# A change to a kernel

A Trainium2 kernel in Tile. Each change is traced through the code before it is run; then its result is given, and at the end why.

## The inputs

From the reference program:

~~~python
D_MODEL = 1024
BATCH = 1
SEQ = 1024
DEPTH = 1
N_META = 16
GRID_W = 64
HEAD_DIM = 64
N_Q_HEADS = 8
N_KV_HEADS = 2
GQA_GROUP = N_Q_HEADS // N_KV_HEADS
ATTN_WIDTH = N_Q_HEADS * HEAD_DIM
KV_WIDTH = N_KV_HEADS * HEAD_DIM
FOURIER_GROUPS = 8
FOURIER_GROUP_DIM = 64
FOURIER_WIDTH = FOURIER_GROUPS * FOURIER_GROUP_DIM
MIX_WIDTH = FOURIER_WIDTH + ATTN_WIDTH
IN_WIDTH = 2 * FOURIER_WIDTH + ATTN_WIDTH + 2 * KV_WIDTH + ATTN_WIDTH
SPLIT_POINTS = (FOURIER_WIDTH, 2 * FOURIER_WIDTH, 2 * FOURIER_WIDTH + ATTN_WIDTH,
                2 * FOURIER_WIDTH + ATTN_WIDTH + KV_WIDTH,
                2 * FOURIER_WIDTH + ATTN_WIDTH + 2 * KV_WIDTH)
Q_BLOCK = 128
ROPE_THETA = 10000.0
AXIS_ROT_DIM = HEAD_DIM // 2
AXIS_N_FREQ = AXIS_ROT_DIM // 2
EPS = 1e-6
PLE_DIM = 256
D_MIX = D_MODEL
RET_HEADS = 4
RET_HEAD_DIM = 128
RET_WIDTH = RET_HEADS * RET_HEAD_DIM
RET_CHUNK = 128
MLA_HEADS = 8
MLA_NOPE_DIM = 64
MLA_ROPE_DIM = 32
MLA_V_DIM = 64
MLA_Q_LORA = 384
def setup_inputs(seed=0):
    out = dict(first_inputs(seed))
    for name, value in second_inputs(seed + 1).items():
        if name != "x":
            out[name + "_2"] = value
    return out
def setup_inputs(seed=0):
    import zlib
    import numpy as np
    out = dict(_drawn_inputs(seed))
    spreads = {}
    factors = {'b_fmix': 3.725,
     'q_norm_g': 8.0,
     'k_norm_g': 8.0,
     'mla_q_norm_2': 7.703,
     'mla_kv_norm_2': 5.123,
     'ple_norm_2': 3.581,
     'b_ple_gate_2': 8.0,
     'ret_gn_w_2': 8.0}
    for name, (base, spread) in spreads.items():
        noise = np.random.default_rng([zlib.crc32(name.encode()), seed]).standard_normal(out[name].shape)
        drawn = base * np.exp(spread * noise) if base else spread * noise
        out[name] = __import__('jax').numpy.asarray(drawn.astype(out[name].dtype))
    for name, factor in factors.items():
        out[name] = (out[name] * factor).astype(out[name].dtype)
    return out
~~~

## The kernel

This version passes the check below. Parts that the changes do not touch are left out, as marked.

~~~python
# ... lines 1 to 3 stand in the diff
import concourse.bass as bass
from concourse import mybir
from concourse.masks import make_identity
F32 = mybir.dt.float32
F32R = mybir.dt.float32r
BF16 = mybir.dt.bfloat16
I32 = mybir.dt.int32
AF = mybir.ActivationFunctionType
ALU = mybir.AluOpType
AX = mybir.AxisListType
PSUM = bass.MemoryType.PSUM
DRAM = bass.MemoryType.DRAM
P = 128
D = 1024
S = 1024
NT = 8
META = 16
L = S + META
EPS = 1e-6
G_CHUNK = [math.exp(P * math.log(1.0 - 2.0 ** (-5.0 - h))) for h in range(4)]
TWO_PI = float(np.nextafter(np.float32(2 * math.pi), np.float32(0)))
def _turn_pieces(n):
    digits = 1591549430918953357688837633725143620344596457404564487476673440588967976342265351
    x = digits * (1 << 200) // 10 ** len(str(digits))
    out, pos = [], 200
    for _ in range(n):
        sh = max(x.bit_length() - 12, 0)
        top = x >> sh
        out.append(float(top) * 2.0 ** (sh - pos))
        x -= top << sh
    return out
TURN = _turn_pieces(6)
def as32(ap):
    return ap.bitcast(F32)
class Ctx:
    def __init__(self, tc, a, out, dbg):
        self.tc, self.nc, self.a, self.out, self.dbg = tc, tc.nc, a, out, dbg
    def setup(self, ctx):
        tc, nc = self.tc, self.nc
        self.cst = ctx.enter_context(tc.tile_pool(name="cst", bufs=1))
        self.dram = ctx.enter_context(tc.tile_pool(name="dram", bufs=1, space=DRAM))
        self.act = ctx.enter_context(tc.tile_pool(name="act", bufs=1, reuse_waits="tile"))
# ... lines 46 to 61 left out
        rows, m = ss.shape
# ... lines 63 to 68 left out
        rows = x.shape[0]
# ... lines 70 to 73 left out
    def transpose_split(self, src, rows, nk, psum, put):
        nc = self.nc
        for k0 in range(0, nk, 4):
            n = min(4, nk - k0)
            pt = psum.tile([P, 4, P], F32, tag="tr", name="pt")
# ... lines 79 to 85 left out
            nc.scalar.copy(out=hi, in_=pt[:, :n, :rows])
            nc.vector.tensor_sub(out=lo, in0=pt[:, :n, :rows], in1=as32(hi))
    def load_split(self, pool, src, k, c, bufs=2, tag="w"):
        nc = self.nc
        st = pool.tile([P, k, c], F32, tag=tag + "s", name="wst", bufs=2)
        nc.sync.dma_start(out=st, in_=src)
        return self.split(pool, st, k, c, bufs, tag)
# ... lines 93 to 103 left out
    def split(self, pool, st, k, c, bufs, tag="w"):
# ... lines 105 to 107 left out
        fs, fh, fl = (t.rearrange("p k c -> p (k c)") for t in (st, wh, wl))
        n = k * c
        for o in range(0, n, 1024):
            e = min(o + 1024, n)
            nc.scalar.copy(out=fh[:, o:e], in_=fs[:, o:e])
        for o in range(0, n, 512):
            e = min(o + 512, n)
            nc.gpsimd.tensor_sub(out=fl[:, o:e], in0=fs[:, o:e], in1=as32(fh[:, o:e]))
        return wh, wl
    def mm3(self, ps, sh, sl, mh, ml, first, last):
# ... lines 118 to 120 left out
        nc.tensor.matmul(ps, sl, mh, start=False, stop=last)
# ... lines 122 to 124 left out
def block_one(cx, xnT_out):
    tc, nc, a, dbg = cx.tc, cx.nc, cx.a, cx.dbg
    w_in = a["w_in"][0]
    with ExitStack() as es:
        UT = [cx.act_pair("ua"), cx.act_pair("ub")]
        right = es.enter_context(tc.tile_pool(name="b1r", bufs=1, side="right", reuse_waits="tile"))
        um = right.tile([P, 2, 8, META], F32R, name="um")
        agate = right.tile([P, 4, S], F32, name="agate")
# ... lines 133 to 137 left out
        with tc.tile_pool(name="p0", bufs=2, side="right", reuse_waits="tile") as xp, \
                tc.tile_pool(name="p0p", bufs=1, space=PSUM) as pp:
            gbc = xp.tile([P, D], F32, name="gbc", bufs=1)
            nc.scalar.dma_start(out=gbc, in_=a["norm_g"][0].partition_broadcast(P))
            for t in list(range(NT)) + [NT]:
                rows = P if t < NT else META
# ... lines 144 to 149 left out
                rs = cx.sumsq_rstd(xt, xn, xp, D)
                nc.vector.scalar_tensor_tensor(
                    out=xn, in0=xt, scalar=rs, in1=gbc[:rows], op0=ALU.mult, op1=ALU.mult
# ... lines 153 to 159 left out
        with tc.tile_pool(name="pe", bufs=1, side="right", reuse_waits="tile") as sp, \
                tc.tile_pool(name="pep", bufs=1, space=PSUM) as pp:
            ple_embed(cx, sp, pp)
            sincos_tables(cx, sp, cx.scd)
        with tc.tile_pool(name="p1w", bufs=1, reuse_waits="tile") as wp, \
                tc.tile_pool(name="p1", bufs=1, side="right", reuse_waits="tile") as sp, \
                tc.tile_pool(name="p1p", bufs=1, space=PSUM) as pp:
# ... lines 167 to 175 left out
            for pr in range(4):
                wh, wl = cx.load_split(wp, w_view(w_in, pr * P, (pr + 1) * P), 8, P)
                fT = sp.tile([P, L], F32, name="fT", bufs=1)
                for half in range(2):
# ... lines 180 to 182 left out
                    nc.scalar.copy(out=fT[:, META + half * 512:META + half * 512 + 512], in_=ps)
                ps = pp.tile([P, 512], F32, tag="mm", name="ps", bufs=3)
                for k in range(8):
                    cx.mm3(ps[:, :META], wh[:, k], wl[:, k], um[:, 0, k], um[:, 1, k], k == 0, k == 7)
                nc.scalar.copy(out=fT[:, :META], in_=ps[:, :META])
# ... lines 188 to 214 left out
                nc.scalar.copy(out=cw.rearrange("p a b -> p (a b)"), in_=ps[:, :256])
                z = sp.tile([87, 12, P], F32, name="z", bufs=1)
                for s in range(4):
                    ps = pp.tile([P, 512], F32, tag="mm", name="ps", bufs=3)
                    for kt in range(3):
                        nc.tensor.matmul(
                            ps[:87, kt * P:(kt + 1) * P],
                            eo[:, s, kt * 87:(kt + 1) * 87],
# ... lines 223 to 226 left out
                    nc.scalar.copy(
# ... lines 228 to 230 left out
                for s in (2, 3, 0, 1):
                    ps = pp.tile([P, 512], F32, tag="dft", name="dps", bufs=4)
                    for kt in range(3):
                        nc.tensor.matmul(
                            ps[:, :261], z[:, 3 * s + kt], tab[:, s, kt], start=(kt == 0), stop=(kt == 2)
# ... lines 236 to 239 left out
                nc.scalar.copy(out=bs[:, 0], in_=be)
                nc.scalar.copy(out=bs[:, 1], in_=bo)
# ... lines 242 to 255 left out
                for half in range(2):
                    hi, lo = mixF[0][half][:, pr], mixF[1][half][:, pr]
                    ys = y[:, half * 512:half * 512 + 512]
                    nc.scalar.copy(out=hi, in_=ys)
                    nc.vector.tensor_sub(out=lo, in0=ys, in1=as32(hi))
            for pr in range(4):
                gh, gl = cx.load_split(wp, w_view(w_in, 1792 + pr * P, 1792 + (pr + 1) * P), 8, P)
                for half in range(2):
# ... lines 264 to 266 left out
                    nc.scalar.activation(
                        out=agate[:, pr, half * 512:half * 512 + 512], in_=ps, func=AF.Silu
                    )
        right = es.enter_context(tc.tile_pool(name="b1q", bufs=1, side="right", reuse_waits="tile"))
        qf = right.tile([P, NT, 512], F32, name="qf")
        v2 = right.tile([P, NT + 1, 2, P], F32R, name="v2")
        ks = [right.tile([P, L], F32R, name=f"ks{j}") for j in range(2)]
        kl = [right.tile([65, L], F32R, name=f"kl{j}") for j in range(2)]
        with tc.tile_pool(name="p1bw", bufs=1, reuse_waits="tile") as wp, \
                tc.tile_pool(name="p1b", bufs=1, side="right", reuse_waits="tile") as sp, \
                tc.tile_pool(name="p1bp", bufs=1, space=PSUM) as pp:
# ... lines 278 to 310 left out
            def chunk(c0):
                W = [cx.load_split(wp, w_view(w_in, c0, c0 + 256, 4 * j, 4 * j + 4), 4, 256, 3)
                     for j in range(2)]
                def run(t):
                    rows = P if t < NT else META
                    ps = pp.tile([P, 256], F32, tag="mm", name="ps", bufs=5)[:rows]
                    for k in range(8):
                        if t < NT:
                            c = (t % 4) * P
                            sh, sl = u_hi(k, t // 4)[:, c:c + P], u_lo(k, t // 4)[:, c:c + P]
                        else:
                            sh, sl = um[:, 0, k], um[:, 1, k]
                        cx.mm3(ps, sh, sl, W[k // 4][0][:, k % 4], W[k // 4][1][:, k % 4], k == 0, k == 7)
# ... lines 324 to 326 left out
            kf = sp.tile([P, NT + 1, P], F32, name="kf")
            for j in range(2):
                nc.gpsimd.memset(as32(kl[j][64:65]), 1.0)
            for t in range(NT + 1):
                rows, ps = run(t)
                rope_norm(
                    ps[:, :P].rearrange("p (h d) -> p h d", h=2), tabs["k"], t, rows, 2,
                    kf[:rows, t].rearrange("p (h d) -> p h d", h=2),
                )
                pv = ps[:, P:].rearrange("p (h d) -> p h d", h=2)
                nc.scalar.copy(out=v2[:rows, t, :, 0:64], in_=pv)
                nc.vector.tensor_sub(
                    out=v2[:rows, t, :, 64:], in0=pv, in1=as32(v2[:rows, t, :, 0:64])
                )
            for t0 in (0, 4, 8):
                n = min(4, NT + 1 - t0)
                w = 512 if t0 < 8 else META
                pt = pp.tile([P, 512], F32, tag="tr", name="ptk", bufs=2)
                for i in range(n):
                    rows = P if t0 + i < NT else META
                    nc.tensor.transpose(
                        pt[:, i * P:i * P + rows], kf[:rows, t0 + i], cx.ident[:rows, :rows]
                    )
                sl = slice(t0 * P, t0 * P + w)
                for j in range(2):
                    r, o = 64 * j, 64 - 64 * j
                    nc.scalar.copy(out=ks[j][r:r + 64, sl], in_=pt[r:r + 64, :w])
                    nc.vector.tensor_copy(out=ks[j][o:o + 64, sl], in_=as32(ks[j][r:r + 64, sl]))
                    nc.vector.tensor_sub(
                        out=kl[j][0:64, sl], in0=pt[r:r + 64, :w], in1=as32(ks[j][r:r + 64, sl])
                    )
            for c in range(2):
                run = chunk(1024 + 256 * c)
                for t in range(NT):
                    rows, ps = run(t)
                    rope_norm(
                        ps.rearrange("p (h d) -> p h d", h=4), tabs["q"], t, rows, 4,
                        qf[:, t, 256 * c:256 * c + 256].rearrange("p (h d) -> p h d", h=4),
                    )
        mixA = cx.act_pair("ma")
        with tc.tile_pool(name="p2", bufs=1, reuse_waits="tile") as sp, \
                tc.tile_pool(name="p2p", bufs=1, space=PSUM) as pp:
            zc = [sp.tile([P, NT, 65], F32, name=f"zc{i}") for i in range(2)]
# ... lines 370 to 379 stand in the diff
                    for i in range(4):
                        nc.tensor.transpose(
                            pt[:64, i * P:(i + 1) * P], qf[:, half * 4 + i, h * 64:(h + 1) * 64], cx.ident
# ... lines 383 to 393 stand in the diff
                    nc.tensor.matmul(
# ... lines 395 to 400 stand in the diff
                        nc.tensor.matmul(
                            mx[:, j], qb[0:64, t * P:(t + 1) * P], ks[kv][0:64, j * 512:j * 512 + 512],
                            start=True, stop=True,
                        )
# ... lines 405 to 410 stand in the diff
                )
                for half in range(2):
                    pc = pp.tile([P, 512], F32, tag="tr", name="pc", bufs=1)
# ... lines 414 to 455 stand in the diff
            tc.tile_pool(name="p3", bufs=1, side="right", reuse_waits="tile") as sp, \
            tc.tile_pool(name="p3p", bufs=1, space=PSUM) as pp:
        W = [cx.load_split(wp, w_view(w_out, 0, D, 2 * j, 2 * j + 2), 2, D, bufs=4) for j in range(4)]
        gf = sp.tile([P, D], F32, name="gf")
        nc.scalar.dma_start(out=gf, in_=a["final_g"].partition_broadcast(P))
        gm = sp.tile([P, D], F32, name="gm")
        nc.scalar.dma_start(out=gm, in_=a["pre_mix_norm_2"][0].partition_broadcast(P))
        for t in range(NT):
            half, c = t // 4, (t % 4) * P
            hx = sp.tile([P, D], F32, name="hx", bufs=3)
            nc.sync.dma_start(out=hx, in_=a["x"][0, t * P:(t + 1) * P])
            for n in range(2):
                ns = slice(n * 512, n * 512 + 512)
                ps = pp.tile([P, 512], F32, tag="mm", name="ps", bufs=4)
                for k in range(8):
                    m = mix[k // 4]
                    cx.mm3(
                        ps, m[0][half][:, k % 4, c:c + P], m[1][half][:, k % 4, c:c + P],
                        W[k // 2][0][:, k % 2, ns], W[k // 2][1][:, k % 2, ns], k == 0, k == 7,
                    )
                nc.vector.tensor_add(out=hx[:, ns], in0=ps, in1=hx[:, ns])
            x1 = sp.tile([P, D], F32, name="x1", bufs=2)
            rs = cx.sumsq_rstd(hx, x1, sp, D)
            nc.vector.scalar_tensor_tensor(out=x1, in0=hx, scalar=rs, in1=gf, op0=ALU.mult, op1=ALU.mult)
            nc.scalar.dma_start(out=cx.x1d[t * P:(t + 1) * P], in_=x1)
            xn = hx
            rs = cx.sumsq_rstd(x1, xn, sp, D)
            nc.vector.scalar_tensor_tensor(out=xn, in0=x1, scalar=rs, in1=gm, op0=ALU.mult, op1=ALU.mult)
            cx.alloc_half(xnT_out, t, "xn")
            def put(k0, n):
                return tuple(xnT_out[k0 // 4][p][half][:, :, c:c + P] for p in range(2))
            cx.transpose_split(xn, P, 8, pp_tr(pp), put)
def sincos_tables(cx, pool, sc):
    nc, a = cx.nc, cx.a
    n = NT * 80
    pi = pool.tile([P, NT], I32, name="posi")
    nc.scalar.dma_start(out=pi, in_=a["positions_2"][0].rearrange("(t p) -> p t", p=P))
    pf = pool.tile([P, NT], F32, name="posf")
    nc.vector.tensor_copy(out=pf, in_=pi)
    inv = pool.tile([P, 80], F32, name="inv")
    nc.scalar.dma_start(out=inv, in_=a["c_inv"].partition_broadcast(P))
    ang = pool.tile([P, NT, 80], F32, name="ang")
    nc.vector.tensor_mul(
        out=ang, in0=pf[:, :, None].to_broadcast([P, NT, 80]),
        in1=inv[:, None, :].to_broadcast([P, NT, 80]),
    )
    ang = ang.rearrange("p t f -> p (t f)")
    ah = pool.tile([P, n], F32R, name="angh")
    nc.vector.tensor_copy(out=ah, in_=ang)
    nc.vector.tensor_sub(out=ang, in0=ang, in1=as32(ah))
    acc = pool.tile([P, n], F32, name="turn")
    ki = pool.tile([P, n], I32, name="ki")
    fr = pool.tile([P, n], F32, name="fr")
    first = True
    for c in TURN:
        for part in (as32(ah), ang):
            nc.vector.tensor_scalar(out=ki, in0=part, scalar1=c, scalar2=None, op0=ALU.mult)
            nc.vector.scalar_tensor_tensor(
                out=acc if first else fr, in0=part, scalar=c, in1=ki, op0=ALU.mult, op1=ALU.subtract
            )
            if not first:
                nc.vector.tensor_add(out=acc, in0=acc, in1=fr)
            first = False
    for i in range(2):
        tb = fr
        nc.vector.tensor_scalar(
            out=tb, in0=acc, scalar1=0.25 if i == 0 else 0.0, scalar2=None, op0=ALU.add
        )
        kr = pool.tile([P, n], F32, name="kr")
        nc.vector.tensor_scalar(out=kr, in0=tb, scalar1=12582912.0, scalar2=None, op0=ALU.add)
        nc.vector.tensor_scalar(out=kr, in0=kr, scalar1=-12582912.0, scalar2=None, op0=ALU.add)
        nc.vector.tensor_sub(out=kr, in0=tb, in1=kr)
        nc.scalar.activation(out=kr, in_=kr, func=AF.Sin, scale=TWO_PI)
        nc.sync.dma_start(out=sc[:, i].rearrange("p t f -> p (t f)"), in_=kr)
def retention(cx, xnT, mixR, sc):
# ... lines 531 to 537 stand in the diff
        nc.gpsimd.tensor_scalar(
            out=cs[:, 2], in0=cs[:, 1], scalar1=-1.0, scalar2=None, op0=ALU.mult
        )
        dm = sp.tile([P, 4, P], F32, name="dm", bufs=1)
        nc.scalar.dma_start(out=dm, in_=a["c_decay"])
        dv = sp.tile([P, 4, 3], F32, name="dv", bufs=1)
        nc.scalar.dma_start(out=dv, in_=a["c_decay_cols"])
        gn = sp.tile([P, 4], F32, name="gn", bufs=1)
        nc.scalar.dma_start(out=gn, in_=a["ret_gn_w_2"][0].rearrange("(h p) -> p h", p=P))
        for h in range(4):
            W = []
            for j in range(2):
                st = wp.tile([P, 4, 4, P], F32, tag="ws", name="wst", bufs=2)
                for q in range(4):
                    nc.sync.dma_start(
                        out=st[:, :, q], in_=w_view(w, 512 * q + P * h, 512 * q + P * h + P, 4 * j, 4 * j + 4)
                    )
                W.append(cx.split(wp, st.rearrange("p k q c -> p k (q c)"), 4, 512, 3))
            R = None
            for t in range(NT):
                half, c = t // 4, (t % 4) * P
                ps = pp.tile([P, 4, P], F32, tag="mm", name="ps", bufs=3)
                pf = ps.rearrange("p q c -> p (q c)")
                for k in range(8):
                    x = xnT[k // 4]
                    cx.mm3(
                        pf, x[0][half][:, k % 4, c:c + P], x[1][half][:, k % 4, c:c + P],
                        W[k // 4][0][:, k % 4], W[k // 4][1][:, k % 4], k == 0, k == 7,
                    )
                sg = sp.tile([P, P], F32, name="sg")
                nc.scalar.activation(out=sg, in_=ps[:, 3], func=AF.Silu)
                v = sp.tile([P, P], F32, name="v")
                nc.scalar.copy(out=v, in_=ps[:, 2])
                x4 = ps[:, 0:2].rearrange("p q (a f) -> p q a f", a=2)
                t1 = sp.tile([P, 2, 2, 64], F32, name="t1")
                t2 = sp.tile([P, 2, 2, 64], F32, name="t2")
                nc.vector.tensor_mul(
# ... lines 575 to 589 left out
                pt = pp.tile([P, 2, P], F32, tag="tr", name="pt", bufs=1)
# ... lines 591 to 593 left out
                nc.scalar.copy(out=qkT, in_=pt)
# ... lines 595 to 602 left out
                if t < NT - 1:
                    nc.tensor.matmul(pu[:, 1], kz, v, start=True, stop=True)
                    Rn = sp.tile([P, P], F32, name="R")
                    if t == 0:
                        nc.scalar.copy(out=Rn, in_=pu[:, 1])
# ... lines 608 to 616 left out
                rs = sp.tile([P, 1], F32, name="rs")
                nc.gpsimd.tensor_scalar(
                    out=rs, in0=mv[:, 1:2], scalar1=dv[:, h, 2:3], scalar2=EPS, op0=ALU.mult, op1=ALU.add
                )
                nc.gpsimd.tensor_tensor(out=rs, in0=rs, in1=cx.mhalf[:, 0:1], op=ALU.pow)
                nc.gpsimd.tensor_mul(out=rs, in0=rs, in1=dv[:, h, 1:2])
                y = sp.tile([P, P], F32, name="y")
                nc.vector.tensor_scalar(
                    out=y, in0=po, scalar1=mv[:, 0:1], scalar2=rs, op0=ALU.subtract, op1=ALU.mult
# ... lines 626 to 630 left out
                nc.scalar.activation(out=hi, in_=py, func=AF.Copy, scale=gn[:, h:h + 1])
                nc.vector.scalar_tensor_tensor(
                    out=lo, in0=py, scalar=gn[:, h:h + 1], in1=as32(hi), op0=ALU.mult, op1=ALU.subtract
# ... lines 634 to 643 left out
def mla_project(cx, xnT, sc, qd, kd, vd):
    tc, nc, a = cx.tc, cx.nc, cx.a
    w = a["w_in_2"][0]
    with tc.tile_pool(name="ct", bufs=1, side="right", reuse_waits="tile") as cp, \
            tc.tile_pool(name="cpp", bufs=1, space=PSUM) as pp:
# ... lines 649 to 651 left out
        with tc.tile_pool(name="lw", bufs=1, reuse_waits="tile") as wp, \
                tc.tile_pool(name="ls", bufs=2, side="right", reuse_waits="tile") as sp:
# ... lines 654 to 662 left out
            for t in range(NT):
# ... lines 664 to 673 left out
                nc.scalar.copy(out=ct.rearrange("p (n c) -> p n c", n=2), in_=ps[:, :, :336])
                cn = sp.tile([P, 640], F32, name="cn")
                for i, (o, n) in enumerate(((0, 384), (384, 256))):
                    rs = cx.sumsq_rstd(ct[:, o:o + n], cn[:, o:o + n], sp, n)
                    nc.vector.scalar_tensor_tensor(
                        out=cn[:, o:o + n], in0=ct[:, o:o + n], scalar=rs, in1=g[:, o:o + n],
# ... lines 680 to 689 left out
            for half in range(2):
                kT = sp.tile([32, 512], F32, name="kT", bufs=1)
                pt = pp.tile([P, 4, P], F32, tag="tr", name="pt", bufs=2)
                for i in range(4):
                    nc.tensor.transpose(pt[:32, i], kr[:, 4 * half + i], cx.ident)
                nc.scalar.copy(out=kT, in_=pt[:32].rearrange("p a b -> p (a b)"))
                nc.sync.dma_start(out=kd[512:544, half * 512:half * 512 + 512], in_=kT)
        with tc.tile_pool(name="uw", bufs=1, reuse_waits="tile") as wp, \
                tc.tile_pool(name="us", bufs=2, side="right", reuse_waits="tile") as sp:
            wk_, wv_ = (a["w_ukv_2"][0].rearrange("(k p) (h j d) -> j p k h d", p=P, j=2, d=64)[j] for j in range(2))
            def load_kv(src):
                st = wp.tile([P, 2, 8, 64], F32, tag="us", name="ust", bufs=2)
                for k in range(2):
                    nc.sync.dma_start(out=st[:, k], in_=src[:, k])
                return cx.split(wp, st.rearrange("p k h d -> p k (h d)"), 2, 512, 2, tag="u")
            wk = load_kv(wk_)
            wv = load_kv(wv_)
            for pr in range(4):
                kt = sp.tile([P, S], F32, name="kt", bufs=1)
                for half in range(2):
                    hs = slice(half * 512, half * 512 + 512)
                    ps = pp.tile([P, 512], F32, tag="mm2", name="pk", bufs=2)
                    for k in range(2):
                        cs_ = slice(pr * P, pr * P + P)
# ... lines 714 to 717 left out
                    nc.scalar.copy(out=kt[:, hs], in_=ps)
                nc.sync.dma_start(out=kd[pr * P:pr * P + P], in_=kt)
            for t in range(NT):
                ts_ = slice(t * P, t * P + P)
                ps = pp.tile([P, 512], F32, tag="mm2", name="pv", bufs=2)
# ... lines 723 to 727 left out
                nc.scalar.copy(out=vt, in_=ps)
                nc.sync.dma_start(out=vd[:, t], in_=vt)
            for g in range(2):
                wq = cx.load_split(wp, w_view(a["w_uq_2"][0], 384 * g, 384 * g + 384), 3, 384, 1, tag="q")
                for th in range(2):
                    qs = sp.tile([P, 4, 384], F32, name="qs", bufs=2)
                    for i in range(4):
                        t = 4 * th + i
                        ts_ = slice(t * P, t * P + P)
# ... lines 737 to 742 left out
                        nc.scalar.copy(out=qs[:, i], in_=ps)
                    qv = qs.rearrange("p t (h d) -> p t h d", h=4)
                    tl = slice(4 * th, 4 * th + 4)
# ... lines 746 to 749 left out
                    nc.sync.dma_start(out=qd[:, tl, 384 * g:384 * g + 384], in_=qs)
def mla_attend(cx, mixM, qd, kd, vd):
    tc, nc, a = cx.tc, cx.nc, cx.a
    scale = 1.0 / math.sqrt(96.0)
    with tc.tile_pool(name="m", bufs=1, reuse_waits="tile") as sp, \
            tc.tile_pool(name="mp", bufs=1, space=PSUM) as pp:
        mk = sp.tile([P, 3, P], BF16, name="mk")
        mf = sp.tile([P, 3, P], F32, name="mf")
        nc.scalar.dma_start(out=mf, in_=a["c_mask"])
        nc.vector.tensor_copy(out=mk, in_=mf)
        idb = sp.tile([P, P], BF16, name="idb")
        nc.vector.tensor_copy(out=idb, in_=cx.ident)
        zc = [sp.tile([P, NT, 97], F32, name=f"zc{i}") for i in range(2)]
        for z in zc:
            nc.gpsimd.memset(z, 0.0)
        qp, ready = {}, {}
        def prep(h):
            if h % 2 == 0:
                qp[h // 2] = sp.tile([P, NT, 192], F32, name="qp", bufs=2)
                nc.sync.dma_start(out=qp[h // 2], in_=qd[:, :, 96 * h:96 * h + 192])
            q = qp[h // 2]
            kf = sp.tile([96, S], F32, name="kf", bufs=2)
            nc.sync.dma_start(out=kf[0:64], in_=kd[64 * h:64 * h + 64])
            nc.sync.dma_start(out=kf[64:96], in_=kd[512:544])
            vf = sp.tile([P, NT, 64], F32, name="vf", bufs=2)
            nc.sync.dma_start(out=vf, in_=vd[:, :, 64 * h:64 * h + 64])
            v2 = sp.tile([P, NT, P], F32R, name="v2", bufs=2)
            nc.scalar.copy(out=v2[:, :, 0:64], in_=vf)
            nc.gpsimd.tensor_sub(out=v2[:, :, 64:], in0=vf, in1=as32(v2[:, :, 0:64]))
            ks = cx.act.tile([P, 4, 512], F32R, tag="act", name="mks", bufs=12)
            ks = ks.rearrange("p (a b) c -> p a (b c)", a=2)
            kh, kl = ks[:, 0], ks[:, 1]
            nc.gpsimd.memset(as32(kh[96:97]), 1.0)
            for half in range(2):
                sl = slice(half * 512, half * 512 + 512)
                nc.scalar.copy(out=kh[:96, sl], in_=kf[:, sl])
                nc.gpsimd.tensor_sub(out=kl[:96, sl], in0=kf[:, sl], in1=as32(kh[:96, sl]))
# ... lines 787 to 792 stand in the diff
                pt = pp.tile([P, 512], F32, tag="tr", name="ptq", bufs=1)
                for i in range(4):
# ... lines 795 to 800 stand in the diff
                mx = pp.tile([P, 1024], F32, tag="mx", name="mx", bufs=1)
                for j in range(0, n, 512):
                    e = min(n, j + 512)
                    diag = e == n
                    nc.tensor.matmul(
                        mx[:, j:e], qh[:96, t * P:(t + 1) * P], kh[:96, j:e], start=True, stop=not diag
# ... lines 807 to 812 stand in the diff
                pc = pp.tile([P, 512], F32, tag="tr", name="pc", bufs=1)
# ... lines 814 to 858 stand in the diff
    for i in range(4):
        nc.tensor.matmul(
            pd[:, i:i + 1], acc[:, i * P:(i + 1) * P], cx.ones[:, 0:1], start=True, stop=True
        )
    r = 64 * (h % 2)
    o = 64 - r
    if h % 2 == 0:
        state[half] = (
            sp.tile([P, 4, 2], F32, tag="rc", name="rc", bufs=4),
            sp.tile([P, 512], F32, tag="ro", name="ro", bufs=3),
        )
    rc, ro = state[half]
    nc.vector.reciprocal(out=rc[:, :, h % 2], in_=pd)
    tmp = sp.tile([P, 512], F32, tag="tmp", name="tmp", bufs=1)
    nc.scalar.copy(out=tmp[r:r + 64], in_=pv[o:o + 64])
    nc.vector.tensor_add(out=ro[r:r + 64], in0=pv[r:r + 64], in1=tmp[r:r + 64])
    if h % 2 == 0:
        return
    rb = pp.tile([P, 512], F32, tag="tr", name="rb", bufs=1)
    rx = sp.tile([P, 4, 2, 64], F32, tag="rx", name="rx", bufs=1)
    nc.gpsimd.tensor_copy(out=rx, in_=rc[:, :, :, None].to_broadcast([P, 4, 2, 64]))
    for i in range(4):
        nc.tensor.matmul(
            rb[:, i * P:(i + 1) * P], rx[:, i].rearrange("p a b -> p (a b)"), cx.ident,
            start=True, stop=True,
        )
    gr = sp.tile([P, 512], F32, tag="gr", name="gr", bufs=1)
    if gate is None:
        nc.vector.tensor_mul(out=gr, in0=rb, in1=ro)
    else:
        nc.vector.tensor_mul(out=gr, in0=rb, in1=gate)
        nc.gpsimd.tensor_mul(out=gr, in0=gr, in1=ro)
    hi, lo = mix[0][half][:, h // 2], mix[1][half][:, h // 2]
    nc.scalar.copy(out=hi, in_=gr)
    nc.vector.tensor_sub(out=lo, in0=gr, in1=as32(hi))
def mixer_out(cx, mix, hnT):
    tc, nc, a = cx.tc, cx.nc, cx.a
    with tc.tile_pool(name="ow", bufs=1, reuse_waits="tile") as wp, \
            tc.tile_pool(name="os", bufs=1, side="right", reuse_waits="tile") as sp, \
            tc.tile_pool(name="op", bufs=1, space=PSUM) as pp:
        W = [cx.load_split(wp, w_view(a["w_o_2"][0], 0, D, 2 * j, 2 * j + 2), 2, D, bufs=4) for j in range(4)]
        gp, gf = cx.bcast(sp, a["post_mix_norm_2"][0], "gp"), cx.bcast(sp, a["pre_ffn_norm_2"][0], "gf")
        for t in range(NT):
# ... lines 902 to 905 left out
            for n in range(2):
                ns = slice(n * 512, n * 512 + 512)
# ... lines 908 to 914 left out
            rs = cx.sumsq_rstd(ps, y, sp, D)
            nc.vector.scalar_tensor_tensor(out=y, in0=ps, scalar=rs, in1=gp, op0=ALU.mult, op1=ALU.mult)
            nc.gpsimd.tensor_add(out=x1, in0=x1, in1=y)
            nc.scalar.dma_start(out=cx.x2d[t * P:(t + 1) * P], in_=x1)
            rs = cx.sumsq_rstd(x1, y, sp, D)
            nc.vector.scalar_tensor_tensor(out=y, in0=x1, scalar=rs, in1=gf, op0=ALU.mult, op1=ALU.mult)
# ... lines 921 to 925 left out
def ffn_and_ple(cx, hnT):
# ... lines 927 to 929 left out
    with tc.tile_pool(name="acc", bufs=1, side="right", reuse_waits="tile") as ap, \
            tc.tile_pool(name="fw", bufs=1, reuse_waits="tile") as wp:
        acc = [ap.tile([P, D], F32, name=f"acc{t}") for t in range(NT)]
        with tc.tile_pool(name="fs", bufs=1, side="right", reuse_waits="tile") as sp, \
                tc.tile_pool(name="fp", bufs=1, space=PSUM) as pp:
            gp = cx.bcast(sp, a["post_ffn_norm_2"][0], "gp")
            f0 = 0
            for gi, gn in enumerate(groups):
# ... lines 938 to 941 left out
                for i in range(gn):
# ... lines 943 to 947 left out
                    for half in range(2):
# ... lines 949 to 962 left out
                        nc.scalar.copy(out=hi, in_=s)
                        nc.vector.tensor_sub(out=lo, in0=s, in1=as32(hi))
                last = gi == len(groups) - 1
# ... lines 966 to 976 left out
                if not last:
                    for c in range(4):
                        wd = down(c)
                        cs = slice(256 * c, 256 * c + 256)
                        for t in range(NT):
                            ps = pp.tile([P, 256], F32, tag="dn", name="dn", bufs=2)
                            product(ps, wd, t)
                            if gi == 0:
                                nc.scalar.copy(out=acc[t][:, cs], in_=ps)
                            else:
                                nc.vector.tensor_add(out=acc[t][:, cs], in0=ps, in1=acc[t][:, cs])
                else:
                    wds = [down(c) for c in range(4)]
                    for t in range(NT):
                        x2 = sp.tile([P, D], F32, name="x2", bufs=2)
                        nc.sync.dma_start(out=x2, in_=cx.x2d[t * P:(t + 1) * P])
                        for c in range(4):
                            cs = slice(256 * c, 256 * c + 256)
                            ps = pp.tile([P, 256], F32, tag="dn", name="dn", bufs=2)
                            product(ps, wds[c], t)
                            nc.vector.tensor_add(out=acc[t][:, cs], in0=ps, in1=acc[t][:, cs])
                        y = sp.tile([P, D], F32, name="y", bufs=1)
                        rs = cx.sumsq_rstd(acc[t], y, sp, D)
                        nc.vector.scalar_tensor_tensor(
                            out=y, in0=acc[t], scalar=rs, in1=gp, op0=ALU.mult, op1=ALU.mult
                        )
                        nc.gpsimd.tensor_add(out=acc[t], in0=x2, in1=y)
                        cx.alloc_half(x3T, t, "x3")
                        half, c = t // 4, (t % 4) * P
                        cx.transpose_split(
                            acc[t], P, 8, pp_tr(pp, 1),
# ... lines 1008 to 1010 left out
        with tc.tile_pool(name="gs", bufs=1, side="right", reuse_waits="tile") as sp, \
                tc.tile_pool(name="gp", bufs=1, space=PSUM) as pp:
            bb = cx.bcast(sp, a["b_ple_gate_2"][0], "bb")
            for c in range(4):
                cs = slice(256 * c, 256 * c + 256)
# ... lines 1016 to 1019 left out
                for t in range(NT):
# ... lines 1021 to 1034 left out
                    nc.vector.tensor_add(out=g, in0=g, in1=acc[t][:, cs])
                    nc.sync.dma_start(out=out[0, t * P:(t + 1) * P, cs], in_=g)
def ple_embed(cx, sp, pp):
# ... lines 1038 to 1040 left out
    for t in range(NT):
# ... lines 1042 to 1046 left out
        for n in range(2):
            ns = slice(n * 512, n * 512 + 512)
# ... lines 1049 to 1051 left out
        rs = cx.sumsq_rstd(ps, e, sp, D)
        nc.vector.scalar_tensor_tensor(out=e, in0=ps, scalar=rs, in1=g, op0=ALU.mult, op1=ALU.mult)
        nc.scalar.dma_start(out=cx.ed[t * P:(t + 1) * P], in_=e)
class pp_tr:
    def __init__(self, pp, bufs=2):
        self.pp, self.bufs = pp, bufs
    def tile(self, shape, dt, tag, name):
        return self.pp.tile(shape, dt, tag=tag, name=name, bufs=self.bufs)
def consts():
# ... lines 1061 to 1075 left out
    for b in range(2):
        sl = slice(64 * b, 64 * b + 64)
        c64[sl, 0, sl] = np.cos(ang) * sc
        c64[sl, 1, sl] = np.sin(ang) * sc
# ... lines 1080 to 1110 left out
def body(tc, a, out, dbg=None):
    with ExitStack() as ctx:
        cx = Ctx(tc, a, out, dbg)
        cx.setup(ctx)
        cx.x1d = cx.dram.tile([S, D], F32, name="x1d")
        cx.x2d = cx.dram.tile([S, D], F32, name="x2d")
        cx.ed = cx.dram.tile([S, D], F32, name="ed")
        cx.scd = cx.dram.tile([P, 2, NT, 80], F32, name="scd")
# ... lines 1119 to 1126 left out
        mixM = cx.act_pair("mm")
        mla_attend(cx, mixM, qd, kd, vd)
        hnT = [[[None, None], [None, None]], [[None, None], [None, None]]]
        mixer_out(cx, [mixR, mixM], hnT)
# ... lines 1131 to 1156 left out
~~~

## The check

Each version is built for the chip and then run in the instruction-level simulator with its race detector on. The run must end, and the outputs must be finite and agree with the reference within bounds. A version can fail by a data race, a semaphore race, a deadlock, NaN or inf, wrong values, a read of memory that it has not written, or a refusal by the build. The simulator fills memory that was never written with NaN and refuses most reads of bytes that still belong to an earlier tile. Tile gives a tile its slot at its first write; tiles of one tag take their slots in the order in which the code first writes them, while other ready work may be reordered; a deadlock over slots is found when the kernel is built. The race detector takes semaphore waits and drains, with what follows from them, as order. Queue order serves between TensorE's matmuls and transposes, except in the row-tile case below; on another engine it does not order a compute instruction's write after an earlier compute instruction's read, whatever the distance. It also counts as data races, when nothing orders them, two engines on one PSUM bank and 32-partition quadrant, reads included; two matmuls from different row tiles of one tiling mode into one bank and quadrant; and two Pool instructions in which different Q7 cores both read or both write the same 16 partitions, the cores being counted from each operand's start partition. A wait on an engine's compute instruction covers its earlier compute instructions. Most reads of SBUF or PSUM bytes last written under another tensor's name are refused, padding included.

## Change 1, to the kernel above

~~~diff
--- before.py
+++ after.py
@@ -1,3 +1,4 @@
+TC_KW = dict(schedule_with_timeline_sim=True)
 import math
 from contextlib import ExitStack
 import numpy as np
@@ -370,10 +371,12 @@
             for z in zc:
                 nc.gpsimd.memset(z, 0.0)
             ready = {}
-            def q_prep(h):
+            def prep(h):
                 qs = cx.act.tile([P, 4, 512], F32R, tag="act", name="qs", bufs=12)
                 qs = qs.rearrange("p (a b) c -> p a (b c)", a=2)
                 qa, qb = ready[h] = (qs[:, 0], qs[0:65, 1])
+                kv = h // 4
+                z = zc[h % 2]
                 for half in range(2):
                     sl = slice(half * 512, half * 512 + 512)
                     pt = pp.tile([P, 512], F32, tag="tr", name="ptq", bufs=1)
@@ -383,11 +386,8 @@
                         )
                     nc.scalar.copy(out=qb[0:64, sl], in_=pt[:64])
                     nc.vector.tensor_sub(out=qa[64:128, sl], in0=pt[:64], in1=as32(qb[0:64, sl]))
-                    nc.vector.tensor_copy(out=qa[0:64, sl], in_=as32(qb[0:64, sl]))
-            def max_prep(h):
-                qa, qb = ready[h]
-                kv = h // 4
-                z = zc[h % 2]
+                    nc.gpsimd.tensor_copy(out=qa[0:64, sl], in_=as32(qb[0:64, sl]))
+                    yield
                 nm = sp.tile([P, 2, NT], F32, tag="nm", name="nm", bufs=2)
                 pm = pp.tile([P, NT, META], F32, tag="tr", name="pm", bufs=1)
                 for t in range(NT):
@@ -395,6 +395,7 @@
                         pm[:, t], qb[0:64, t * P:(t + 1) * P], ks[kv][0:64, S:L], start=True, stop=True
                     )
                 nc.vector.tensor_reduce(out=nm[:, 1], in_=pm, axis=AX.X, op=ALU.max)
+                yield
                 for t in range(NT):
                     mx = pp.tile([P, 2, 512], F32, tag="mx", name="mx", bufs=1)
                     for j in range(2):
@@ -405,6 +406,7 @@
                     nc.vector.tensor_reduce(
                         out=nm[:, 0, t:t + 1], in_=mx, axis=AX.XY, op=ALU.max
                     )
+                    yield
                 nc.vector.tensor_max(out=nm[:, 0], in0=nm[:, 0], in1=nm[:, 1])
                 nc.vector.tensor_scalar(
                     out=z[:, :, 64], in0=nm[:, 0], scalar1=-1.0, scalar2=None, op0=ALU.mult
@@ -414,42 +416,46 @@
                     for i in range(4):
                         nc.tensor.transpose(pc[:65, i * P:(i + 1) * P], z[:, half * 4 + i], cx.ident)
                     nc.scalar.copy(out=qb[64:65, half * 512:half * 512 + 512], in_=pc[64:65])
-            def main(h, half, state):
+                    yield
+            def scores(h, half, kt):
                 qa, qb = ready[h]
                 kv = h // 4
                 sl = slice(half * 512, half * 512 + 512)
-                pv = pp.tile([P, 512], F32, tag="pv", name="pv", bufs=2)
-                acc = sp.tile([P, 512], F32, tag="acc", name="acc", bufs=2)
-                prev = None
-                for kt in range(NT + 1):
-                    rows = P if kt < NT else META
-                    kc = slice(kt * P, kt * P + rows)
-                    s = pp.tile([P, 512], F32, tag="s", name="s", bufs=3)[:rows]
-                    nc.tensor.matmul(s, ks[kv][:, kc], qa[:, sl], start=True, stop=False)
-                    nc.tensor.matmul(s, kl[kv][:, kc], qb[:, sl], start=False, stop=True)
-                    p = sp.tile([P, 512], F32, tag="p", name="p", bufs=4)[:rows]
-                    nc.scalar.activation(out=p, in_=s, func=AF.Exp, scale=0.125)
-                    ph = sp.tile([P, 512], F32R, tag="ph", name="ph", bufs=3)[:rows]
-                    pl = sp.tile([P, 512], F32R, tag="pl", name="pl", bufs=3)[:rows]
-                    nc.scalar.copy(out=ph, in_=p)
-                    nc.vector.tensor_sub(out=pl, in0=p, in1=as32(ph))
-                    nc.tensor.matmul(pv, v2[:rows, kt, kv], ph, start=(kt == 0), stop=False)
-                    nc.tensor.matmul(pv, v2[:rows, kt, kv], pl, start=False, stop=(kt == NT))
-                    if kt == 1:
-                        nc.gpsimd.tensor_add(out=acc, in0=prev, in1=p)
-                    elif kt > 1:
-                        nc.gpsimd.tensor_add(out=acc[:rows], in0=acc[:rows], in1=p)
-                    prev = p
-                attend_tail(cx, sp, pp, h, half, acc, pv, state, mixA, agate[:, h // 2, sl])
-            q_prep(0)
-            max_prep(0)
+                rows = P if kt < NT else META
+                kc = slice(kt * P, kt * P + rows)
+                s = pp.tile([P, 512], F32, tag="s", name="s", bufs=3)[:rows]
+                nc.tensor.matmul(s, ks[kv][:, kc], qa[:, sl], start=True, stop=False)
+                nc.tensor.matmul(s, kl[kv][:, kc], qb[:, sl], start=False, stop=True)
+                p = sp.tile([P, 512], F32, tag="p", name="p", bufs=6)[:rows]
+                nc.scalar.activation(out=p, in_=s, func=AF.Exp, scale=0.125)
+                ph = sp.tile([P, 512], F32R, tag="ph", name="ph", bufs=4)[:rows]
+                pl = sp.tile([P, 512], F32R, tag="pl", name="pl", bufs=4)[:rows]
+                nc.scalar.copy(out=ph, in_=p)
+                nc.vector.tensor_sub(out=pl, in0=p, in1=as32(ph))
+                return p, ph, pl
+            def values(h, half, kt, p, ph, pl, st):
+                kv = h // 4
+                rows = P if kt < NT else META
+                sl = slice(half * 512, half * 512 + 512)
+                if kt == 0:
+                    st["pv"] = pp.tile([P, 512], F32, tag="pv", name="pv", bufs=2)
+                    st["acc"] = sp.tile([P, 512], F32, tag="acc", name="acc", bufs=2)
+                pv, acc = st["pv"], st["acc"]
+                nc.tensor.matmul(pv, v2[:rows, kt, kv], ph, start=(kt == 0), stop=False)
+                nc.tensor.matmul(pv, v2[:rows, kt, kv], pl, start=False, stop=(kt == NT))
+                if kt == 1:
+                    nc.gpsimd.tensor_add(out=acc, in0=st["p"], in1=p)
+                elif kt > 1:
+                    nc.gpsimd.tensor_add(out=acc[:rows], in0=acc[:rows], in1=p)
+                st["p"] = p
+                if kt == NT:
+                    attend_tail(cx, sp, pp, h, half, acc, pv, state, mixA, agate[:, h // 2, sl])
             state = {}
-            for h in range(8):
-                if h + 1 < 8:
-                    q_prep(h + 1)
-                    max_prep(h + 1)
-                for half in range(2):
-                    main(h, half, state)
+            with tc.manual_schedule():
+              weave(
+                [(h, half, kt) for h in range(8) for half in range(2) for kt in range(NT + 1)],
+                prep, scores, values, 18, 2,
+            )
     mix = [mixF, mixA]
     w_out = a["w_out"][0]
     with tc.tile_pool(name="p3w", bufs=1, reuse_waits="tile") as wp, \
@@ -531,7 +537,7 @@
     tc, nc, a = cx.tc, cx.nc, cx.a
     w = a["w_in_2"][0]
     with tc.tile_pool(name="rw", bufs=1, reuse_waits="tile") as wp, \
-            tc.tile_pool(name="rs", bufs=2, side="right", reuse_waits="tile") as sp, \
+            tc.tile_pool(name="rs", bufs=4, side="right", reuse_waits="tile") as sp, \
             tc.tile_pool(name="rp", bufs=1, space=PSUM) as pp:
         cs = sp.tile([P, 3, NT, 64], F32, name="cs", bufs=1)
         nc.scalar.dma_start(out=cs[:, 0:2], in_=sc[:, :, :, 0:64])
@@ -787,6 +793,7 @@
             qs = cx.act.tile([P, 4, 512], F32R, tag="act", name="mqs", bufs=12)
             qs = qs.rearrange("p (a b) c -> p a (b c)", a=2)
             qh, ql = qs[:, 0], qs[:, 1]
+            ready[h] = (qh, ql, kh, kl, v2)
             o = 96 * (h % 2)
             for half in range(2):
                 sl = slice(half * 512, half * 512 + 512)
@@ -795,6 +802,7 @@
                     nc.tensor.transpose(pt[:96, i * P:(i + 1) * P], q[:, half * 4 + i, o:o + 96], cx.ident)
                 nc.scalar.copy(out=qh[:96, sl], in_=pt[:96])
                 nc.vector.tensor_sub(out=ql[:96, sl], in0=pt[:96], in1=as32(qh[:96, sl]))
+                yield
             nm = sp.tile([P, NT], F32, name="nm", bufs=2)
             for t in range(NT):
                 n = (t + 1) * P
@@ -807,6 +815,7 @@
                     )
                 nc.tensor.matmul(mx[:, n - P:n], idb, mk[:, 0], start=False, stop=True)
                 nc.vector.tensor_reduce(out=nm[:, t:t + 1], in_=mx[:, :n], axis=AX.X, op=ALU.max)
+                yield
             z = zc[h % 2]
             nc.vector.tensor_scalar(out=z[:, :, 96], in0=nm, scalar1=-1.0, scalar2=None, op0=ALU.mult)
             for half in range(2):
@@ -814,45 +823,70 @@
                 for i in range(4):
                     nc.tensor.transpose(pc[:97, i * P:(i + 1) * P], z[:, half * 4 + i], cx.ident)
                 nc.scalar.copy(out=qh[96:97, half * 512:half * 512 + 512], in_=pc[96:97])
-            ready[h] = (qh, ql, kh, kl, v2)
-        def main(h, half, state):
+                yield
+        def geometry(half, kt):
+            d = kt - 4 * half
+            return d, min(max(d, 0) * P, 256)
+        def scores(h, half, kt):
             qh, ql, kh, kl, v2 = ready[h]
-            base = half * 512
+            d, off = geometry(half, kt)
+            qc = slice(half * 512 + off, half * 512 + 512)
+            kc = slice(kt * P, kt * P + P)
+            s = pp.tile([P, 512], F32, tag="s", name="s", bufs=3)[:, off:]
+            nc.tensor.matmul(s, kh[:97, kc], qh[:97, qc], start=True, stop=False)
+            nc.tensor.matmul(s, kh[:96, kc], ql[:96, qc], start=False, stop=False)
+            nc.tensor.matmul(s, kl[:96, kc], qh[:96, qc], start=False, stop=(d < 0))
+            if d == 3:
+                nc.tensor.matmul(s, idb, mk[:, 1:3].rearrange("p a b -> p (a b)"), start=False, stop=True)
+            elif d >= 0:
+                nc.tensor.matmul(s[:, :P], idb, mk[:, 2], start=False, stop=True)
+            p = sp.tile([P, 512], F32, name="p", bufs=8)[:, off:]
+            nc.scalar.activation(out=p, in_=s, func=AF.Exp, scale=scale)
+            ph = sp.tile([P, 512], F32R, name="ph", bufs=5)[:, off:]
+            pl = sp.tile([P, 512], F32R, name="pl", bufs=5)[:, off:]
+            nc.scalar.copy(out=ph, in_=p)
+            nc.vector.tensor_sub(out=pl, in0=p, in1=as32(ph))
+            return p, ph, pl
+        def values(h, half, kt, p, ph, pl, st):
+            v2 = ready[h][4]
+            d, off = geometry(half, kt)
             last = 4 * half + 3
-            pv = pp.tile([P, 512], F32, tag="pv", name="pv", bufs=2)
-            acc = sp.tile([P, 512], F32, name="acc", bufs=2)
-            for kt in range(last + 1):
-                d = kt - 4 * half
-                off = min(max(d, 0) * P, 256)
-                n = 512 - off
-                qc = slice(base + off, base + 512)
-                kc = slice(kt * P, kt * P + P)
-                s = pp.tile([P, 512], F32, tag="s", name="s", bufs=3)[:, off:]
-                nc.tensor.matmul(s, kh[:97, kc], qh[:97, qc], start=True, stop=False)
-                nc.tensor.matmul(s, kh[:96, kc], ql[:96, qc], start=False, stop=False)
-                nc.tensor.matmul(s, kl[:96, kc], qh[:96, qc], start=False, stop=(d < 0))
-                if d == 3:
-                    nc.tensor.matmul(s, idb, mk[:, 1:3].rearrange("p a b -> p (a b)"), start=False, stop=True)
-                elif d >= 0:
-                    nc.tensor.matmul(s[:, :P], idb, mk[:, 2], start=False, stop=True)
-                p = (acc if kt == 0 else sp.tile([P, 512], F32, name="p", bufs=4))[:, off:]
-                nc.scalar.activation(out=p, in_=s, func=AF.Exp, scale=scale)
-                ph = sp.tile([P, 512], F32R, name="ph", bufs=3)[:, off:]
-                pl = sp.tile([P, 512], F32R, name="pl", bufs=3)[:, off:]
-                nc.scalar.copy(out=ph, in_=p)
-                nc.vector.tensor_sub(out=pl, in0=p, in1=as32(ph))
-                nc.tensor.matmul(pv[:, off:], v2[:, kt], ph, start=(kt == 0), stop=False)
-                nc.tensor.matmul(pv[:, off:], v2[:, kt], pl, start=False, stop=(kt == last))
-                if kt > 0:
-                    nc.gpsimd.tensor_add(out=acc[:, off:], in0=acc[:, off:], in1=p)
-            attend_tail(cx, sp, pp, h, half, acc, pv, state, mixM, None)
-        prep(0)
+            if kt == 0:
+                st["pv"] = pp.tile([P, 512], F32, tag="pv", name="pv", bufs=2)
+                st["acc"] = sp.tile([P, 512], F32, name="acc", bufs=2)
+            pv, acc = st["pv"], st["acc"]
+            nc.tensor.matmul(pv[:, off:], v2[:, kt], ph, start=(kt == 0), stop=False)
+            nc.tensor.matmul(pv[:, off:], v2[:, kt], pl, start=False, stop=(kt == last))
+            if kt == 1:
+                if off:
+                    nc.gpsimd.tensor_copy(out=acc[:, :off], in_=st["p"][:, :off])
+                nc.gpsimd.tensor_add(out=acc[:, off:], in0=st["p"][:, off:], in1=p)
+            elif kt > 1:
+                nc.gpsimd.tensor_add(out=acc[:, off:], in0=acc[:, off:], in1=p)
+            st["p"] = p
+            if kt == last:
+                attend_tail(cx, sp, pp, h, half, acc, pv, state, mixM, None)
         state = {}
-        for h in range(8):
-            if h + 1 < 8:
-                prep(h + 1)
-            for half in range(2):
-                main(h, half, state)
+        with tc.manual_schedule():
+          weave(
+            [(h, half, kt) for h in range(8) for half in range(2) for kt in range(4 * half + 4)],
+            prep, scores, values, 12, 2,
+        )
+def weave(steps, prep, scores, values, per_head, ahead):
+    for _ in prep(0):
+        pass
+    st, done, gen = {}, {}, iter(())
+    for i in range(len(steps) + ahead):
+        if i < len(steps):
+            if i % per_head == 0:
+                for _ in gen:
+                    pass
+                h = steps[i][0] + 1
+                gen = prep(h) if h < 8 else iter(())
+            done[i] = scores(*steps[i])
+            next(gen, None)
+        if i >= ahead:
+            values(*steps[i - ahead], *done.pop(i - ahead), st)
 def attend_tail(cx, sp, pp, h, half, acc, pv, state, mix, gate):
     nc = cx.nc
     pd = pp.tile([P, 4], F32, tag="tr", name="pd", bufs=1)
~~~

### Trace

**Step 1. Hunks in order.**
- `TC_KW = dict(schedule_with_timeline_sim=True)`: a new module name. Its reader is not printed.
- Block one, `p2`: `q_prep` and `max_prep` merge into the generator `prep`. One copy into `qa[0:64]` moves from Vector to GpSimd, and `yield`s are added.
- Block one, main loop: `main` splits into `scores` and `values`. `p` goes 4 to 6 buffers, `ph`/`pl` 3 to 4. The loop becomes `weave(..., 18, 2)` under `tc.manual_schedule()`.
- `retention`: pool `rs` goes from `bufs=2` to `bufs=4`.
- `mla_attend`: `prep` becomes a generator and `ready[h]` is set earlier. `main` splits the same way, `p` becomes 8 buffers and `ph`/`pl` 5, and step 0 no longer aliases `acc`. The loop becomes `weave(..., 12, 2)`.
- New function `weave`.

**Step 2. The GpSimd copy.** `nc.gpsimd.tensor_copy(out=qa[0:64, sl], in_=as32(qb[0:64, sl]))` reads and writes SBUF only. The Trainium skill's PSUM page bars GpSimd from PSUM; neither operand is there. The input is written just before by `nc.scalar.copy(out=qb[0:64, sl], in_=pt[:64])`, under the same tile. Both operands start at partition 0, so each Q7 core reads and writes its own 16 partitions. Rows 64 to 127 of `qa` still come from Vector. The operand is legal and its bytes are written.

**Step 3. Block one, PSUM and yields.** `tr` has 1 bank, `mx` 2, `pv` 2, `s` 3: eight banks, as before. Can a `tr` tile be live across a `yield`, so that `pd` or `rb` in `attend_tail` must wait for a later read? `ptq` is read by the ACT copy and the Vector subtract before the yield; `pm` by its reduce; `pc` by its copy. No `tr` or `mx` tile is open at a yield. In `attend_tail`, `pd` is read by `reciprocal` before `rb` is written. This closes.

**Step 4. Block one, `weave` trips.** A head has 2 × 9 = 18 steps, matching `per_head`. `prep` has 2 + 1 + 8 + 2 = 13 yields, so it is used up before step 18 of the head.
- Trip i=0: scores step 0, first segment of `prep(1)`, no values.
- Trip i=2: scores 2, third segment, values step 0, where `pv` and `acc` are named.
- Trip i=18: scores of head 1, first segment of `prep(2)`, values step 16 of head 0.

`prep(2)` writes a new `qs`. Head 0's `qs` is last read by scores step 17, at i=17, so only two are live. `v2`, `ks` and `kl` here belong to the whole block, and `values` reads nothing that `prep` writes.

With a lag of 2, three `ph` and three `pl` are live against 4 slots. At most four `p` are live, counting `st["p"]`, against 6. `acc` is first written at kt=1 from `st["p"]` and `p`; the kt=8 step adds only 16 rows. The final trips i=144 and 145 run values only. Block one holds.

**Step 5. `retention`.** Four buffers for the default tags grow the side pool. Those with `bufs=1` keep their size. The total cannot be formed from the printed lines, and four slots create no new wait.

**Step 6. `mla_attend`, step 0 and the accumulator.** `acc` is no longer `p` of kt 0. At kt=1, half 0, d=1 and off=128. The line `nc.gpsimd.tensor_copy(out=acc[:, :off], in_=st["p"][:, :off])` fills columns 0 to 127 from `p` of kt 0, whose off is 0. The add fills columns 128 to 511. For `st["p"][:, off:]` the earlier view starts at column 0, so the indices agree. In half 1, d=-3 and off=0, so the add fills everything. All 512 columns are written before `attend_tail` reads them.

**Step 7. `mla_attend`, the `act` tag.** `mixR` and `mixM`, if four tiles each as `[part][half]` suggests, plus two heads of `mks` and `mqs` make 12. Head h-1's `kh`, `kl`, `qh`, `ql` are last read by scores at step 12h-1, emitted before `prep(h+1)` begins. These do not block.

**Step 8. `mla_attend`, `v2`.** Unlike those tiles, `v2` is read in `values`, which lags by two steps. The tile is `v2 = sp.tile([P, NT, P], F32R, name="v2", bufs=2)`, which the diff leaves alone. A head has 4 + 8 = 12 steps; `prep` has 2 + 8 + 2 = 12 yields. Is head h-1's `v2` finished when `prep(h+1)` writes its own?
- i=0: `prep(0)` has run, so `v2(0)` holds slot 0. The first segment of `prep(1)` takes slot 1.
- i=11: scores step 11, the last yield of `prep(1)`, values step 9.
- i=12: `prep(1)` drains and `gen = prep(2)`. Scores step 12 (head 1) is issued, then `next(gen, None)` runs `prep(2)` to its first yield. That segment holds `nc.scalar.copy(out=v2[:, :, 0:64], in_=vf)`, the first write of `v2(2)`. Only afterwards is values step 10 = (0, 1, 6) issued, which reads `v2(0)`.
- i=13: scores 13, the second segment of `prep(2)`, then values step 11 = (0, 1, 7), the last reader of `v2(0)`.

So three `v2` tiles are wanted with two slots: the write of `v2(2)` is placed ahead of two reads of `v2(0)` that must free its slot.

**Step 9. Could the engines still get through, each keeping its own order?** The ACT copy into `v2(2)` must wait for PE's matmuls of values step 11. Behind that copy on ACT stands `nc.scalar.copy(out=qh[:96, sl], in_=pt[:96])` for half 0. On PE, the half 1 transposes into `ptq` come at i=13, before values step 11. They write a `tr` tile with `bufs=1`, so they need the half 0 `ptq` read by that ACT copy. The chain closes: ACT `v2(2)` copy, PE values 11, PE half 1 transposes, ACT `qh` copy, ACT `v2(2)` copy. The Trainium skill states ScalarE's queue is strict FIFO and that MATMULs start and complete in program order, so neither queue can step past. An allocator going in code order stops even sooner, as no slot is free at that write.

**Step 10. Could reordering rescue it?** A free scheduler might move the values ahead. The block sits in `with tc.manual_schedule():`, whose name and the hand-woven order point to code order being kept. Its implementation is not printed.

**Step 11. Other places in `mla_attend`.** `kf` and `vf` are last read inside `prep`. `qp` has two slots for head pairs and is read only in `prep`. `nm` has two. `p`, `ph` and `pl` have slack. No other tag has the late-reader pattern.

**Step 12. Weighing.** The `v2` cycle arises at i=12 on every run of the code order, and slot cycles show at build time. The unprinted space total in `retention` is a lesser risk. The forecast is a deadlock over the two `v2` slots.

Verdict before the run: it deadlocks (chance of passing: 6 in 100).

### Result

The version deadlocked.

~~~text
DeadlockException: Deadlock detected!
Tile kf_10411 (needed by I-10412, InstDMACopy from kernel.py::778) is waiting for a slot of tag 'kf' (without tag= or offset=, a tile's tag is its name) of pool 'm' (bufs=2); all of that tag's slots are held by kf_10132, kf_9855.
Tile v2_9860 (needed by I-9861, InstTensorCopy from kernel.py::783) is waiting for a slot of tag 'v2' (without tag= or offset=, a tile's tag is its name) of pool 'm' (bufs=2); all of that tag's slots are held by v2_9517, v2_9607.
Tile ptq_9891 (needed by I-9892, InstMatmult from kernel.py::802) is waiting for a slot of tag 'tr' of pool 'mp' (bufs=1); all of that tag's slots are held by ptq_9870.
If the tiles on a line above must be live at the same time, raise bufs= for their tag or give some of them another tag.
  line 1187, in kernel: with tile.TileContext(nc) as tc:
~~~

## Trying a fix

Step 8 found it, and step 9 the ring. `v2_9860` is head 2's tile, refused while heads 0 and 1 hold `v2_9517` and `v2_9607`; `ptq_9891` waits behind `ptq_9870`; head 4's `kf_10411` is downstream. The first write must follow values step 11; moving it needs no third slot.

~~~diff
--- before.py
+++ after.py
@@ -781,6 +781,4 @@
             nc.sync.dma_start(out=vf, in_=vd[:, :, 64 * h:64 * h + 64])
             v2 = sp.tile([P, NT, P], F32R, name="v2", bufs=2)
-            nc.scalar.copy(out=v2[:, :, 0:64], in_=vf)
-            nc.gpsimd.tensor_sub(out=v2[:, :, 64:], in0=vf, in1=as32(v2[:, :, 0:64]))
             ks = cx.act.tile([P, 4, 512], F32R, tag="act", name="mks", bufs=12)
             ks = ks.rearrange("p (a b) c -> p a (b c)", a=2)
@@ -804,4 +802,6 @@
                 nc.vector.tensor_sub(out=ql[:96, sl], in0=pt[:96], in1=as32(qh[:96, sl]))
                 yield
+            nc.scalar.copy(out=v2[:, :, 0:64], in_=vf)
+            nc.gpsimd.tensor_sub(out=v2[:, :, 64:], in0=vf, in1=as32(v2[:, :, 0:64]))
             nm = sp.tile([P, NT], F32, name="nm", bufs=2)
             for t in range(NT):
~~~

The two writes now open the third segment of `prep`. For head 2 that is trip 14, after trip 13 issued head 0's last values, so every slot wait looks back in code order. Head 2's first values come at trip 26, well after the writes. `vf` merely lives two segments longer within its two slots, and no space is added. What remains is a fault hidden by the deadlock, such as an unprinted space total or a race in the woven order. Chance of passing: 84 in 100.

The patched version passed the check.

The run confirms that two `v2` slots suffice once the split of `vf` opens the third segment; the patched version was not run on a chip. The patch cures the fault and keeps every hunk of the change. It gives up two trips of early start for that split, and `vf` stays in use longer. The try's sentence that the first write must follow values step 11 is stricter than needed: a write ahead of that read may wait, so long as nothing the read needs is queued behind it. With `ahead` = 2 the new place is after the read, so no such wait arises; another lag needs a new count.

## Why change 1 failed

With two slots, the first write of head h+1's `v2` waits for the last `values` read of head h-1. The change put that write ahead of the read, and the read stood on the tensor engine behind transposes that needed a scalar copy queued behind the write. The slot wait rests on the check's text: a tile takes its slot at its first write. That the scalar and tensor engines kept the code order is inferred from the message.

Before the change, `main(h, half, state)` issued all reads of a head before the loop reached the next `prep(h + 1)`, so the order of the code kept the two apart.

On a chip. The build stops while the instructions are being ordered, so no program exists and nothing reaches a chip.

The trace in hindsight. Step 8 decided it, by setting the 12 steps of a head against a lag of 2. Step 9's chain through `ptq` matches the message. The result settles step 10's doubt: reordering did not rescue the order, though `manual_schedule` is not printed. Step 7's count of 12 `act` tiles rested on a guess about `act_pair`, and step 5's space total could not be formed; the patched version keeps both unchanged and passes, so neither was a fault. The waiting `kf` tile was not foreseen, but it is likely a consequence of the same blocked scalar copy.

To carry over. When a software pipeline delays the last reader of a rotating tile, find the trip and the place in it where the producer that reuses the slot first writes, and compare them with the delayed reader's. If the write comes first, check whether anything that the reader needs is queued behind it; if so, and the engines keep the order of the code, as under `manual_schedule`, the build deadlocks. Check tiles read in the delayed stage separately from those read in the early stage.
